# A change to a kernel

A Trainium2 kernel in raw Bass. Each change is traced through the code before it is run; then its result is given, and at the end why.

## The inputs

From the reference program:

~~~python
D_MODEL = 1024
BATCH = 1
SEQ = 512
DEPTH = 2
DEC_BATCH = 8
DEC_SEQ = 4
PAST_LEN = 4096
PAGE_SIZE = 128
N_MIXERS = 2
N_LRU = (DEPTH + 1) // 2
N_GDN = DEPTH // 2
CONV_W = 4
LRU_WIDTH = D_MODEL
LRU_BLOCKS = 4
LRU_BW = LRU_WIDTH // LRU_BLOCKS
LRU_C = 8.0
GDN_HEADS = 8
GDN_DK = 128
GDN_DV = 128
GDN_QK = GDN_HEADS * GDN_DK
GDN_VW = GDN_HEADS * GDN_DV
GDN_CONV_DIM = 2 * GDN_QK + GDN_VW
GDN_IN_DIM = GDN_CONV_DIM + GDN_VW + 2 * GDN_HEADS
GDN_CHUNK = 64
MEM_LEN = 256
XA_HEADS = 4
XA_HD = D_MODEL // XA_HEADS
D_FF = 3 * D_MODEL
N_EXPERTS = 8
TOP_K = 2
D_FF_EXPERT = D_FF // 2
DN_ALPHA = (2 * DEPTH) ** 0.25
DN_BETA = (8 * DEPTH) ** -0.25
LN_EPS = 1e-5
RMS_EPS = 1e-6
kernel_name = "hybrid_rglru_gdn_memxattn_decode_step"
~~~

The reference program's inputs, by name, type and shape:

~~~text
x_prompt: float32 [1, 512, 1024]
x_sample: float32 [8, 4, 1024]
mem_prompt: float32 [1, 256, 1024]
state_lru_h: float32 [1, 8, 1024]
state_lru_conv: float32 [1, 8, 3, 1024]
state_gdn_s: float32 [1, 8, 8, 128, 128]
state_gdn_conv: float32 [1, 8, 3, 3072]
cache_mem_k: float32 [2, 8, 256, 4, 256]
cache_mem_v: float32 [2, 8, 256, 4, 256]
ln_g: float32 [2, 3, 1024]
ln_b: float32 [2, 3, 1024]
xa_wq: float32 [2, 1024, 1024]
xa_wk: float32 [2, 1024, 1024]
xa_wv: float32 [2, 1024, 1024]
xa_wo: float32 [2, 1024, 1024]
lru_w_in: float32 [1, 1024, 2048]
lru_conv_w: float32 [1, 4, 1024]
lru_conv_b: float32 [1, 1024]
lru_gate_w: float32 [1, 4, 256, 512]
lru_gate_b: float32 [1, 4, 512]
lru_lambda: float32 [1, 1024]
lru_w_out: float32 [1, 1024, 1024]
gdn_w_in: float32 [1, 1024, 4112]
gdn_conv_w: float32 [1, 4, 3072]
gdn_a_log: float32 [1, 8]
gdn_dt_bias: float32 [1, 8]
gdn_norm_g: float32 [1, 128]
gdn_w_out: float32 [1, 1024, 1024]
ffn_w_gu: float32 [1, 1024, 6144]
ffn_w_down: float32 [1, 3072, 1024]
moe_router: float32 [1, 1024, 8]
moe_w_gu: float32 [1, 8, 1024, 3072]
moe_w_down: float32 [1, 8, 1536, 1024]
~~~

## The kernel

This version passes the check below. Parts that the changes do not touch are left out, as marked.

~~~python
import concourse.bass as bass
from concourse import mybir
from contextlib import ExitStack
P = 128
D, KT = 1024, 8
TP, NB, TS = 512, 8, 4
NS = NB * TS
T = TP + NS
HT = T // 2
CW, HIST = 4, 3
EXTP = HIST + TP
SEG = HIST + TS
# ... lines 13 to 16 left out
GH, C, NC = 8, 128, 4
NT = NC + 1
NE, FF, FT = 8, 1536, 12
HALVES = 2
# ... lines 21 to 28 stand in the diff
WIDE = 4
SPLITS = 4
TBANK = (5, 6, 7, 0, 1, 2, 3, 5, 6, 7)
EARLY = 3
BLK = 4
ALPHA = float((2 * NL) ** 0.25)
LRU_C = 8.0
RAW, SPLIT, PIECES = 4, 2, 4
RING, PAIRS = 3, NB
# ... lines 38 to 43 stand in the diff
    _in[_r % 2] += _n
    _out += _n
    IN_BY.append(_in[_r % 2])
    OUT_BY.append(_out)
_COLS = [("lcw", 8 * 4), ("lcb", 8), ("lgb", 16), ("lam", 8), ("h0", 64), ("lhist", 192),
         ("lng", 48), ("lnb", 48), ("gcw", 96), ("ng", 1), ("router", 64), ("wba", 128),
# ... lines 50 to 55 left out
_TABS = [("ident", 128), ("ones", 128), ("mincl", 128), ("levels", LEVELS * 128), ("smincl", 32), ("smask", NB)]
# ... lines 57 to 80 left out
    start, before = chain.base + chain.k, chain.total
# ... lines 82 to 95 left out
def trunk(nc, I, O):
    F, R = mybir.dt.float32, mybir.dt.float32r
    ALU, ACT, AX = mybir.AluOpType, mybir.ActivationFunctionType, mybir.AxisListType
    MUL, ADD, SUB = ALU.mult, ALU.add, ALU.subtract
    ds = bass.ds
    with ExitStack() as ctx:
# ... lines 102 to 108 left out
        flat = lambda v: v.rearrange("p a b -> p (a b)")
# ... lines 110 to 122 left out
        lnsq = sb("lnsq", [P, 2, T])
        lnr = sb("lnr", [P, T])
        ps = ctx.enter_context(nc.psum_tensor("ps", [P, 8, 512], F))
# ... lines 126 to 130 left out
        rows_y = nc.dram_tensor("rows_y", (ROWS, D), F, kind="Internal").ap()
# ... lines 132 to 146 left out
        def pc(name, a=0, b=None):
            lo, hi = PO[name]
            return par[:, lo + a:(hi if b is None else lo + b)]
# ... lines 150 to 152 left out
        ident, ones = tc("ident"), tc("ones")
# ... lines 154 to 163 left out
        ld_x, ld_par, ld_tab = sem("ld_x"), sem("ld_par"), sem("ld_tab")
# ... lines 165 to 187 left out
        r_pe, r_act, r_dve = sem("r_pe"), sem("r_act"), sem("r_dve")
# ... lines 189 to 195 left out
        m_sent, m_in, m_x, m_xe = sem("m_sent"), [sem("m_in0"), sem("m_in1")], sem("m_x"), sem("m_xe")
# ... lines 197 to 199 left out
        m_sum, SUM = lru_dve, 6 * BLK
# ... lines 201 to 204 left out
        m_silu, m_h, m_yt, m_tr, m_ye, m_out = (sem("m_silu"), sem("m_h"), sem("m_yt"), sem("m_tr"),
                                                sem("m_ye"), sem("m_out"))
        c_in_y, c_stat, c_rstd, c_norm, c_tr, c_ev = ([sem(f"c_in_y{t}") for t in range(NT)], sem("c_stat"),
                                                      sem("c_rstd"), sem("c_norm"), sem("c_tr"), sem("c_ev"))
# ... lines 209 to 277 left out
        A_p, A_pt = tk(4, MEM), tk(MT, TP)
        A_own = tk(KT, NB * NS)
        A_diag = A_own.rearrange("p g (b c) -> p g b c", b=NB)
        A_st = flat(A_pt).rearrange("p (a b) -> p a b", b=MEM)
# ... lines 282 to 284 left out
        own = bass.AP(A_own.tensor, A_own.offset, [A_own.ap[0], [NB * NS, KT], [NS + TS, NB], [1, TS]])
        crossed = ps[:, 3, 0:2 * P].rearrange("p (a h t) -> p h a t", a=2, h=XH)
        high, low = (v[:, :, TP:T].rearrange("p (h a) t -> p h a t", a=2) for v in (xh, xl))
# ... lines 288 to 290 left out
        R_i = tk(NT, 8).bitcast(mybir.dt.uint32)
        R_f, R_w, R_g, R_o, R_row = tk(NT, 8), tk(NT, 2), tk(NT, NE), tk(NT, NE), tk(T)
        R_over = tk(1).bitcast(mybir.dt.int32)
        R_sel, R_cum, R_sl, R_tmp = tk(NT + 1, 8), tk(NT + 1, 8), tk(NT, 8), tk(NT, 8)
# ... lines 295 to 298 left out
        R_at = tk(2, NT)
        R_slot = tk(2, NT).bitcast(mybir.dt.uint32)
        M_tri = tk(P)
        C_st, C_mv, C_rs, C_nb = tk(NT, 12), tk(NT, 2), tk(NT, 1), tk(NT, 1)
        M_half, M_sum, M_hf = tk(2, CMAX), tk(2, CMAX), tk(2, CMAX)
        tk(-(M_hf.offset - work[:, :].offset) % 8)
        M_x1 = tk(2 * KT * CMAX)
        M_hs = tk(2 * FT * CMAX)
# ... lines 307 to 312 stand in the diff
                return (moe_x0, moe_x1)[r % 2][:, 0:2 * KT * c].rearrange("p (k a c) -> p k a c", a=2, c=c)
            return (flat(x), M_x1)[r % 2][:, 0:KT * c].rearrange("p (k c) -> p k c", c=c)
        def hidden_of(r):
            c = CAPS[r]
            if r < WIDE:
# ... lines 318 to 320 left out
        T_x, M_in, M_y = tk(NT, D), [tk(2, D), tk(2, D)], tk(2, D)
        M_s, M_yt = tk(2, CMAX), tk(2, CMAX)
        tk = carve(moe_x, 2 * KT * T)
        Y_in = [(tk(D), tk(D)) for _ in range(NC)] + [(M_in[0][:, 0, :], M_in[0][:, 1, :])]
# ... lines 325 to 337 left out
        tk = carve(flat(x), KT * T)
# ... lines 339 to 345 left out
        G_spread = flat(G_t)
        spread = [G_spread[:, i * NB * NS:(i + 1) * NB * NS].rearrange("p (b c) -> p b c", b=NB) for i in range(2)]
        own_s = [bass.AP(v.tensor, v.offset, [v.ap[0], [NS + TS, NB], [1, TS]]) for v in spread]
        G_strips = [v[:, 0:2, :] for v in G_dt]
        G_sq, G_qg = lnsq[:, 0, :], lnsq[:, 1, :]
        G_ors = lnr
# ... lines 352 to 355 left out
        def _(sp):
            def load(t, offset, shift, lo=0, hi=RAW):
                for j in range(lo, hi):
# ... lines 359 to 362 left out
                    sp.dma_start(raw[:, j:j + 1, :, :], I["weights"][ds(t * RAW + (j + shift), 1)].rearrange(
# ... lines 364 to 370 left out
            def cache(l):
                for i in range(RING, PAIRS):
                    sp.wait_ge(c_used, PAIRS * l + i - RING + 1)
                    sp.dma_start(A_ring[i % RING], I["cache"][l, 2 * i:2 * i + 2].rearrange("i p c -> p i c")).then_inc(
# ... lines 375 to 377 left out
            sp.dma_start(x[:, :, :], I["xT"]).then_inc(ld_x, 16)
# ... lines 379 to 398 left out
            sp.wait_ge(r_dve, ORDER)
            held = [sp.value_load(R_ki[0:1, r:r + 1], min_val=0, max_val=NE - 1) for r in range(NE)]
            def expert_slot(n):
                r, q = divmod(n, 36)
                j = (S_MOE + n) % RAW
                sp.dma_start(raw[:, j:j + 1, :, :], I["weights"][ds(held[r] * 36 + (W_MOE + q), 1)].rearrange(
# ... lines 405 to 408 left out
            sp.wait_ge(r_dve, COUNTED)
# ... lines 410 to 414 left out
            with sp.Else():
                for n in range(RAW, NE * 36):
                    if n - RAW < WIDE * 36:
# ... lines 418 to 424 left out
        def _(pool):
            nc.gpsimd.memset(flat(lnsq)[:, 0:D], 0.0).then_inc(zeroed, 1)
            pool.wait_ge(ld_tab, 16)
            one_col = tc("ones", 0, 1).to_broadcast((P, KT * P // PIECES))
            def split(t, first, offset):
                for j in range(RAW):
# ... lines 431 to 433 left out
                    for q in range(PIECES):
                        k0, k1 = q * KT // PIECES, (q + 1) * KT // PIECES
                        nc.gpsimd.tensor_tensor(flat(h1[:, k0:k1]), flat(r1[:, k0:k1]), one_col, MUL).then_inc(pool_hi, 1)
                    for q in range(PIECES):
                        k0, k1 = q * KT // PIECES, (q + 1) * KT // PIECES
                        pool.wait_ge(pool_hi, PIECES * t * RAW + (PIECES * (j - offset) + q + 1))
                        low = nc.gpsimd.tensor_tensor(flat(l1[:, k0:k1]), flat(r1[:, k0:k1]), flat(h1[:, k0:k1]).bitcast(F), SUB)
# ... lines 441 to 454 left out
            pool.wait_ge(r_dve, COUNTED)
# ... lines 456 to 458 left out
            with pool.Else():
                pool.wait_ge(zero_st, 16 * ZEROS)
                pool.wait_ge(r_dve, SLOTTED)
                for tt in range(NT):
                    n = P if tt < NC else NS
                    pool.wait_ge(t_h, NT + tt + 1)
                    for m in range(2):
                        nc.gpsimd.indirect_dma_start(
                            out=rows_x, out_offset=bass.IndirectOffsetOnAxis(ap=R_slot[0:n, m, tt:tt + 1], axis=0),
                            in_=T_x[0:n, tt, :], in_offset=None).then_inc(m_sent, 16)
                pool.wait_ge(m_sent, 16 * 2 * NT)
                def fetch(r):
                    c, b = CAPS[r], BASE[r]
                    if r >= 2:
                        pool.wait_ge(m_x, r - 1)
# ... lines 474 to 476 left out
                def hidden_parts(r, f):
                    c, n = CAPS[r], r * FT + f
# ... lines 479 to 482 left out
                    nc.gpsimd.tensor_tensor(own[:, f, 1, :], M_hf[:, f % 2, 0:c], own[:, f, 0, :].bitcast(F), SUB).then_inc(m_hp, 1)
                for r in range(3):
                    fetch(r)
                for f in range(FT - 1):
                    hidden_parts(0, f)
                for r in range(NE):
                    c, b = CAPS[r], BASE[r]
# ... lines 490 to 495 stand in the diff
                        pool.dma_start(rows_y[b + P:b + c, :], M_y[2 * P - c:P, 1, :]).then_inc(m_out, 16)
                    if r + 3 < NE:
                        fetch(r + 3)
# ... lines 499 to 511 stand in the diff
            mm = nc.tensor.matmul
            def lin_steps(slot, direct, par_, i, ah, al, fresh=None, per=6, signals=(ln_xh, ln_xl)):
                pe.wait_ge(w_split, slot + (1 - direct))
                c = 0
# ... lines 516 to 566 left out
            def layer_norm(n):
# ... lines 568 to 575 left out
                for h in range(2):
                    last = mm(ps[:, 6 + h, 0:HT], ones, lnsq[:, 0, h * HT:(h + 1) * HT], start=True, stop=True)
                last.then_inc(ln_sum, 1)
                pe.wait_ge(z_sq, n + 1)
                for h in range(2):
                    last = mm(ps[:, 4 + h, 0:HT], ones, lnsq[:, 1, h * HT:(h + 1) * HT], start=True, stop=True)
# ... lines 582 to 585 left out
            def last_norm(n):
                pe.wait_ge(z_sum, n + 1)
                for h in range(2):
                    last = mm(ps[:, 4 + h, 0:HT], ones, lnsq[:, 0, h * HT:(h + 1) * HT], start=True, stop=True)
                last.then_inc(ln_sum, 1)
                for k in range(KT):
                    pe.wait_ge(ln_sq, k + 1)
                    for h in range(2):
                        last = mm(ps[:, 6 + h, 0:HT], ones, lnsq[:, k % 2, h * HT:(h + 1) * HT],
# ... lines 595 to 880 left out
            def head(h):
# ... lines 882 to 890 left out
                nc.tensor.transpose(ps[0:NS, 7, 320:320 + NS], G_sbl[0:NS, :], ident[0:NS, 0:NS]).then_inc(d_pt, 1)
# ... lines 892 to 966 left out
            for v in range(1, LEVELS):
                last = nc.tensor.transpose(ps[:, 5 + v // 4, (v % 4) * P:(v % 4 + 1) * P], tc("levels", v * P, (v + 1) * P), ident)
# ... lines 969 to 985 left out
            def turn_tokens(lo, hi):
                for i in range(lo, hi):
                    hf, tt = divmod(i, NT)
# ... lines 989 to 991 left out
                    for k in range(4):
                        last = nc.tensor.transpose(ps[0:w, TBANK[i], k * P:(k + 1) * P], x[:, 4 * hf + k, tt * P:tt * P + w], ident)
                    last.then_inc(t_tr, 1)
            for k in range(KT):
                pe.wait_ge(ln_x, KT * 4 + k + 1)
                for tt in range(NT):
                    n = P if tt < NC else NS
                    last = mm(ps[0:n, tt, 0:NE], x[:, k, tt * P:tt * P + n], pc("router", 8 * k, 8 * k + 8),
                              start=(k == 0), stop=(k == KT - 1))
                if k == KT - 1:
                    last.then_inc(r_pe, 1)
# ... lines 1003 to 1005 left out
            pe.wait_ge(r_dve, LOADED)
            turn_tokens(EARLY, EARLY + 4)
            pe.wait_ge(r_act, TRIANGLE)
            pe.wait_ge(r_dve, CHOSEN)
            mm(ps[:, 4, 0:(NT + 1) * 8], M_tri, R_sel.rearrange("p a b -> p (a b)"), start=True, stop=False)
            mm(ps[:, 4, 0:(NT + 1) * 8], ones, R_cum.rearrange("p a b -> p (a b)"), start=False, stop=True).then_inc(r_pe, 1)
            turn_tokens(EARLY + 4, 2 * NT)
            def expert_rows(r):
                c = CAPS[r]
                pe.wait_ge(m_in[r % 2], IN_BY[r])
                if r:
                    pe.wait_ge(m_ye, KT * (r - 1))
                for k in range(KT):
                    o = (k % 2) * CMAX
                    last = nc.tensor.transpose(ps[:, 4 + k // 2, o:o + P], M_in[r % 2][:, 0, k * P:(k + 1) * P], ident)
                    if c > P:
                        last = nc.tensor.transpose(ps[:, 4 + k // 2, o + c - P:o + c], M_in[r % 2][:, 1, k * P:(k + 1) * P], ident)
                last.then_inc(m_x, 1)
            def turn(r, d):
                c = CAPS[r]
                pe.wait_ge(m_yt, KT * r + d + 1)
                if d >= 2:
                    pe.wait_ge(m_ye, KT * r + d - 1)
                elif d == 0 and r + 1 < NE:
                    if r + 1 < WIDE:
                        pe.wait_ge(m_xl, XL + KT // 2 * (r + 2))
                    else:
                        pe.wait_ge(m_xe, KT // 2 * (r + 2))
                last = nc.tensor.transpose(ps[:, 4 + d % 2, 0:P], M_yt[:, d % 2, 0:P], ident)
# ... lines 1035 to 1040 stand in the diff
                pe.wait_ge(m_xe, KT // 2 * (r + 1))
                for q in range(24):
                    slot, g, j = e36 + q, q // 4, q % 4
                    if j % 2 == 0:
                        ge(pe, m_h, (r - WIDE) * FT + g * 2 + (j // 2 - 1))
                    if r == WIDE and q in (0, 2):
# ... lines 1047 to 1049 left out
                        last = mm(ps[:, j // 2, (j % 2) * c:(j % 2 + 1) * c], raw[:, slot % RAW, k, :], own[:, k, :],
                                  start=(k == 0), stop=(k == KT - 1))
                    last.then_inc(w_used, 1)
                    if q == 1 and r == WIDE:
# ... lines 1054 to 1059 stand in the diff
                for q in range(KT * FT):
                    d, f = divmod(q, FT)
                    slot, k = e36 + 24 + q // KT, q % KT
                    if k == 0:
# ... lines 1064 to 1077 left out
            def wide_expert(r):
                own, hid, base = rows_of(r), hidden_of(r), r * 36
                pe.wait_ge(m_xl, XL + KT // 2 * (r + 1))
                for q in range(24):
                    f, j = q // 2, q % 2
                    if j == 0:
                        if r or f >= 2:
                            pe.wait_ge(m_sum, SUM + r * FT + f - 1)
# ... lines 1086 to 1095 left out
                for q in range(KT * FT):
# ... lines 1097 to 1100 left out
                    if q == 0:
                        pe.wait_ge(m_sum, SUM + r * FT + FT - 1)
                    elif f == 0 and d == 2:
                        pe.wait_ge(m_sum, SUM + r * FT + FT)
# ... lines 1105 to 1113 left out
            pe.wait_ge(r_dve, COUNTED)
            over = pe.value_load(R_over[0:1, 0:1], min_val=0, max_val=1)
            with pe.If(over > 0):
                pe.wait_ge(r_dve, GATES)
                for tt in range(NC):
                    nc.tensor.transpose(ps[0:NE, 5, tt * P:(tt + 1) * P], R_gp[:, tt, :], ident)
                nc.tensor.transpose(ps[0:NE, 6, 0:NS], R_gp[0:NS, NC, :], ident[0:NS, 0:NS]).then_inc(r_pe, 1)
                pe.wait_ge(r_row, 2)
                experts(NE, S_MOE, 32, HALVES, 5)
                pe.wait_ge(f_y, KT * (HALVES + NE))
                last_norm(5)
            with pe.Else():
                expert_rows(0)
# ... lines 1127 to 1134 stand in the diff
                        if tt >= 2:
                            pe.wait_ge(c_ev, 2 * (tt - 2) + hf + 1)
                        for k in range(4):
                            last = nc.tensor.transpose(ps[:, b, k * P:k * P + n], T_x[0:n, tt, (4 * hf + k) * P:(4 * hf + k + 1) * P],
                                                       ident[0:n, 0:n])
                        last.then_inc(c_tr, 1)
            pe.end_ifs()
        @nc_block.scalar
        def _(act):
            A = nc.scalar.activation
            s = Serial(act, act_chain)
            act.dma_start(A_mem, I["memT"].rearrange("p (a b) -> p a b", b=MEM)).then_inc(mem_in, 16)
            act.wait_ge(mem_in, 16)
            act.dma_start(tab[:, :], I["tables"]).then_inc(ld_tab, 16)
            act.dma_start(par[:, :], I["params"]).then_inc(ld_par, 16)
            lgw = I["lru_gate"]
# ... lines 1151 to 1164 left out
            act.wait_ge(ld_x, 16)
# ... lines 1166 to 1172 left out
            for i in range(ZEROS):
                n = min(P, ROWS - i * P)
                act.dma_start(rows_x[i * P:i * P + n, :], flat(lnsq)[0:n, 0:D]).then_inc(zero_st, 16)
            act.wait_ge(ld_par, 16)
            act.wait_ge(ld_tab, 16)
            def squares(n):
                act.preload_act_table_set("natural_log_exp_and_others")
                for t in range(KT):
# ... lines 1181 to 1186 left out
                    s(A(lnr[:, :] if t else lnsq[:, 1, :], x[:, t, :], ACT.Square), z_pw, KT * n + t + 1)
            def upper(n, k):
                act.wait_ge(ln_n, n * KT + k + 1)
                s(A(xh[:, k, :], x[:, k, :], ACT.Identity, bias=pc("lnb", n * 8 + k, n * 8 + k + 1),
                    scale=pc("lng", n * 8 + k, n * 8 + k + 1)), ln_xh, n * KT + k + 1)
            def result(n, k):
                act.wait_ge(ln_n, n * KT + k + 1)
                s(A(x[:, k, :], x[:, k, :], ACT.Identity, bias=pc("lnb", n * 8 + k, n * 8 + k + 1),
                    scale=pc("lng", n * 8 + k, n * 8 + k + 1)), ln_x, n * KT + k + 1)
            def layer_norm(n):
                lo, hi = KV1_AT[n] if n in KV1_AT else (0, 0)
                act.wait_ge(ln_sum, n + 1)
                s(A(two(lnsq[:, 0, :]), pair(3), ACT.Square, scale=D ** -0.5), z_mean, n + 1)
# ... lines 1200 to 1202 left out
                s(A(lnr[:, :], lnr[:, :], ACT.Ln, bias=pc("eps5"), scale=1.0 / D))
                s(A(lnr[:, :], lnr[:, :], ACT.Exp, scale=-0.5), ln_std, n + 1)
# ... lines 1205 to 1214 left out
            def last_norm(n):
                act.preload_act_table_set("natural_log_exp_and_others")
                for k in range(KT):
# ... lines 1218 to 1220 left out
                    s(A(lnsq[:, k % 2, :], x[:, k, :], ACT.Square), ln_sq, k + 1)
                act.wait_ge(ln_var, n + KT)
                s(A(two(lnr[:, :]), pair(3), ACT.Ln, bias=pc("eps5"), scale=1.0 / D))
                s(A(lnr[:, :], lnr[:, :], ACT.Exp, scale=-0.5), ln_std, n + 1)
# ... lines 1225 to 1232 left out
            def piece(l, i):
                act.dma_start(A_ring[i], I["cache"][l, 2 * i:2 * i + 2].rearrange("i p c -> p i c")).then_inc(c_in[i], 16)
# ... lines 1235 to 1295 left out
            def sigmoid(b):
                ge(act, lru_dve, 6 * (b - 1) + 6)
                for g in range(4):
                    act.wait_ge(lru_gate_full, 4 * b + g + 1)
                    dst = (L_r, L_i)[g // 2]
# ... lines 1301 to 1384 left out
            def rows(h):
                ge(act, d_at, h)
                for r, dst in enumerate((G_gc, G_be)):
                    act.dma_start(dst, I["scratch"][r, h:h + 1, :].to_broadcast((P, T))).then_inc(d_row, 16)
            def history(h):
                ge(act, d_conv, 3 * (h - 1) + 1)
                act.dma_start(G_hist, I["gdn_hist"][h].rearrange("p (a b) -> p a b", a=3)).then_inc(d_hist, 16)
# ... lines 1392 to 1411 left out
            def state_in(h):
                ge(act, d_sout, 32 * h)
                act.dma_start(G_s0, I["gdn_s0"][h].rearrange("p (a b) -> p a b", a=NB)).then_inc(d_s0, 16)
# ... lines 1415 to 1435 left out
            for r in range(2):
                act.dma_start(I["scratch"][r], B_r[r][0:GH, :]).then_inc(row_st, 16)
# ... lines 1438 to 1523 left out
            act.dma_start(A_mem, I["memT"].rearrange("p (a b) -> p a b", b=MEM)).then_inc(mem_in, 16)
# ... lines 1525 to 1528 left out
            for i in range(RING):
                piece(1, i)
            attention(1)
            act.wait_ge(out_done, 128)
# ... lines 1533 to 1538 stand in the diff
                act.wait_ge(t_tr, i + 1)
                s(A(T_x[0:w, tt, 512 * hf:512 * hf + 512], ps[0:w, TBANK[i], :], ACT.Copy), t_h, i + 1)
            act.wait_ge(r_dve, DIFFERENCE)
            s(A(R_w[:, :, 0:1], R_w[:, :, 0:1], ACT.Exp), r_act, EXPONENT)
            def expert_rows(r):
                c = CAPS[r]
                act.wait_ge(m_x, r + 1)
                own = rows_of(r)
                for i in range(KT // 2):
                    s(A(own[:, 2 * i:2 * i + 2, 0, :] if r < WIDE else own[:, 2 * i:2 * i + 2, :],
                        ps[:, 4 + i, 0:2 * CMAX].rearrange("p (a b) -> p a b", b=CMAX)[:, :, 0:c], ACT.Copy),
                      m_xe, KT // 2 * r + i + 1)
            def evict(r, d):
# ... lines 1552 to 1556 left out
                s(A(M_yt[:, d % 2, 0:CAPS[r]], ps[:, 2 + d % 2, 0:CAPS[r]], ACT.Copy), m_yt, r * KT + d + 1)
            def expert(r):
                c, e12, e36 = CAPS[r], r * FT, S_MOE + r * 36
                for f in range(FT):
                    act.wait_ge(w_used, e36 + 2 * f + 2)
                    ge(act, m_h, e12 - WIDE * FT + f - 1)
# ... lines 1563 to 1567 left out
            def high_weights(n):
                if n < WIDE * 36:
# ... lines 1570 to 1573 left out
            def wide_expert(r):
                c, e12, base = CAPS[r], r * FT, r * 36
                own = hidden_of(r)
                for f in range(FT):
# ... lines 1578 to 1584 left out
                    act.wait_ge(m_sum, SUM + e12 + f + 1)
# ... lines 1586 to 1600 left out
                        s(A(M_half[:, d % 2, 0:c], ps[:, d % 4, c:2 * c], ACT.Copy), m_half, HALF + r * PER + FT + d + 1)
                        d += 1
                    high_weights(base + n + SPLITS)
            act.wait_ge(r_dve, COUNTED)
# ... lines 1605 to 1617 stand in the diff
                    s(A(xh[:, k, :], x[:, k, :], ACT.Copy), ln_xh, KT * (NLN - 2) + k + 1)
                act.wait_ge(r_row, 2)
                act.dma_start(I["scratch"][0], R_row[0:NE, :]).then_inc(row_st, 16)
                act.wait_ge(row_st, 48)
                def gate_row(e, first):
                    if not first:
                        act.wait_ge(f_h, (e + HALVES) * FT)
                    act.dma_start(F_g, I["scratch"][0, ds(e, 1), :].to_broadcast((P, T))).then_inc(g_in, 16)
# ... lines 1626 to 1638 left out
            with act.Else():
# ... lines 1640 to 1643 left out
                for r in range(NE):
                    (wide_expert if r < WIDE else expert)(r)
                act.preload_act_table_set("natural_log_exp_and_others")
                for tt in range(NT):
                    n = P if tt < NC else NS
                    act.wait_ge(c_stat, tt + 1)
                    s(A(C_rs[0:n, tt, :], C_mv[0:n, tt, 1:2], ACT.Ln, bias=pc("eps5")[0:n, :]))
# ... lines 1651 to 1656 left out
        def _(dve):
            V = nc.vector
            s = Serial(dve, dve_chain)
            def split_low(dst, src, hi, sm, val):
                s(V.tensor_tensor(dst, src, hi.bitcast(F), SUB), sm, val)
# ... lines 1662 to 1666 left out
            def layer_norm(n):
                def centre(k):
                    s(V.scalar_tensor_tensor(two(x[:, k, :]), pair(3), -1.0 / D, two(x[:, k, :]), MUL, ADD))
# ... lines 1670 to 1672 left out
                s(V.tensor_tensor(two(lnr[:, :]), pair(2), two(lnsq[:, 0, :]), SUB))
                s(V.tensor_scalar(lnr[:, :], lnr[:, :], 0.0, None, ALU.max), z_var, n + 1)
                centre(1)
                dve.wait_ge(ln_std, n + 1)
                for k in range(KT):
                    if k >= 2:
                        centre(k)
                    s(V.tensor_tensor(x[:, k, :], x[:, k, :], lnr[:, :], MUL), ln_n, n * KT + k + 1)
# ... lines 1681 to 1684 left out
            def last_norm(n):
# ... lines 1686 to 1688 left out
                for k in range(KT):
                    s(V.scalar_tensor_tensor(two(x[:, k, :]), pair(2), -1.0 / D, two(x[:, k, :]), MUL, ADD), ln_d, k + 1)
                dve.wait_ge(ln_std, n + 1)
                for k in range(KT):
                    s(V.tensor_tensor(x[:, k, :], x[:, k, :], lnr[:, :], MUL), ln_n, n * KT + k + 1)
            def add_tile(t, n):
                if t:
                    s(V.tensor_tensor(lnsq[:, 0, :], x[:, 0, :] if t == 1 else lnsq[:, 0, :], x[:, t, :], ADD),
                      *((z_sum, n + 1) if t == KT - 1 else ()))
            def add_square(t, n):
                if t:
                    dve.wait_ge(z_pw, KT * n + t + 1)
                    add = V.tensor_tensor(lnsq[:, 1, :], lnsq[:, 1, :], lnr[:, :], ADD)
                    s(add, *((z_acc, (KT - 2) * n + t) if t < KT - 1 else (z_sq, n + 1)))
            def residual(slot, n):
                done = (0, 1, 1, 2, 3)[n]
                for t in range(8):
                    if n == 3:
                        s(V.tensor_tensor(x[:, t, :], xh[:, t, :].bitcast(F), xl[:, t, :].bitcast(F), ADD))
# ... lines 1708 to 1972 left out
            def head(h):
# ... lines 1974 to 2023 left out
                for c in range(NC):
                    dve.wait_ge(d_o, h * NC + (c + 1))
                    if c:
                        s(V.scalar_tensor_tensor(G_s[:, c % 2, :], G_s[:, (c + 1) % 2, :], G_eg[:, p, c * P + P - 1:c * P + P],
                                                 ps[:, 4, c * P:(c + 1) * P], MUL, ADD), d_s, h * NC + (c + 1))
# ... lines 2029 to 2051 left out
            for r in range(NE):
                s(V.memset(R_limit[:, r:r + 1], 8.0 * CAPS[r]))
                s(V.memset(R_base[:, r:r + 1], BASE[r] - 1.0))
# ... lines 2055 to 2060 left out
            dve.wait_ge(r_pe, LOGITS)
            s(V.tensor_copy(R_l[:, 0:NC, :], ps[:, 0:NC, 0:NE]))
            s(V.tensor_copy(R_l[0:NS, NC, :], ps[0:NS, NC, 0:NE]), r_dve, LOADED)
            for tt in range(NT):
                s(V.max(R_m[:, tt, :], R_l[:, tt, :]))
                s(V.max_index(R_i[:, tt, :], R_m[:, tt, :], R_l[:, tt, :]))
            s(V.tensor_tensor(R_w[:, :, 0:1], R_m[:, :, 1:2], R_m[:, :, 0:1], SUB), r_dve, DIFFERENCE)
            s(V.tensor_copy(R_f, R_i))
            iob = pc("iota").unsqueeze(1).to_broadcast((P, NT, 8))
            for m, dst in ((0, R_g), (1, R_o)):
                s(V.tensor_tensor(dst, iob, R_f[:, :, m:m + 1].to_broadcast((P, NT, 8)), ALU.is_equal))
            s(V.tensor_tensor(R_sel[:, 0:NC, :], R_g[:, 0:NC, :], R_o[:, 0:NC, :], ADD))
            s(V.tensor_tensor(R_sel[0:NS, NC, :], R_g[0:NS, NC, :], R_o[0:NS, NC, :], ADD))
            s(V.tensor_copy(R_cum[:, 1, :], R_sel[:, 0, :]))
            for u in range(1, NT):
                s(V.tensor_tensor(R_cum[:, u + 1, :], R_cum[:, u, :], R_sel[:, u, :], ADD), *((r_dve, CHOSEN) if u == NT - 1 else ()))
            dve.wait_ge(r_pe, RANKS)
            s(V.scalar_tensor_tensor(R_key, ps[:, 4, NT * 8:(NT + 1) * 8], 8.0, pc("iota"), MUL, SUB))
            s(V.max(R_km, R_key))
            s(V.max_index(R_ki, R_km, R_key), r_dve, ORDER)
            s(V.tensor_tensor(R_ov, R_km, R_limit, ALU.is_gt))
            s(V.tensor_reduce(R_over, R_ov, AX.X, ALU.max), r_dve, COUNTED)
            s(V.tensor_copy(R_kf, R_ki))
            s(V.tensor_tensor(R_perm, R_kf.unsqueeze(1).to_broadcast((P, NE, 8)),
                              pc("iota").unsqueeze(2).to_broadcast((P, NE, 8)), ALU.is_equal))
            s(V.tensor_tensor(R_pb, R_perm, R_base.unsqueeze(1).to_broadcast((P, NE, 8)), MUL))
            s(V.tensor_reduce(R_start, R_pb, AX.X, ADD))
            s(V.tensor_tensor(R_sl[:, 0:NC, :], ps[:, 4, 0:NC * 8].rearrange("p (a b) -> p a b", b=8),
                              R_start.unsqueeze(1).to_broadcast((P, NC, 8)), ADD))
            s(V.tensor_tensor(R_sl[0:NS, NC, :], ps[0:NS, 4, NC * 8:NT * 8], R_start[0:NS, :], ADD))
            for m, src in ((0, R_g), (1, R_o)):
                s(V.tensor_tensor(R_tmp, R_sl, src, MUL))
                s(V.tensor_reduce(R_at[:, m, :], R_tmp, AX.X, ADD))
            s(V.tensor_copy(R_slot, R_at), r_dve, SLOTTED)
            dve.wait_ge(r_act, EXPONENT)
# ... lines 2096 to 2101 stand in the diff
                if d == 0 and r:
                    dve.wait_ge(m_out, OUT_BY[r - 1])
                s(V.tensor_copy(M_y[:, 0:n, d * P:(d + 1) * P], ps[:, 4 + d % 2, 0:n * P].rearrange("p (a b) -> p a b", b=P)),
                  m_ye, r * KT + d + 1)
            def expert(r):
                c, e12, own = CAPS[r], r * FT, hidden_of(r)
                for f in range(FT):
                    dve.wait_ge(m_silu, e12 + f + 1)
                    s(V.tensor_tensor(own[:, f, :], M_s[:, f % 2, 0:c], ps[:, f % 2, c:2 * c], MUL), m_h, e12 - WIDE * FT + f + 1)
                    if f == 0 and r == WIDE:
# ... lines 2112 to 2117 stand in the diff
                if n < WIDE * 36:
                    slot = S_MOE + n
                    dve.wait_ge(m_wh, WH + n + 1)
                    s(V.tensor_tensor(moe_wl[:, n % SPLITS], raw[:, slot % RAW], moe_wh[:, n % SPLITS].bitcast(F), SUB), m_wl, WL + n + 1)
            def low_rows(r):
                if r < WIDE:
                    c, own = CAPS[r], rows_of(r)
                    for i in range(KT // 2):
                        dve.wait_ge(m_xe, KT // 2 * r + i + 1)
                        s(V.tensor_tensor(own[:, 2 * i:2 * i + 2, 1, :],
                                          ps[:, 4 + i, 0:2 * CMAX].rearrange("p (a b) -> p a b", b=CMAX)[:, :, 0:c],
                                          own[:, 2 * i:2 * i + 2, 0, :].bitcast(F), SUB), m_xl, XL + KT // 2 * r + i + 1)
            def wide_expert(r):
                c, e12, base = CAPS[r], r * FT, r * 36
                own = hidden_of(r)
                for f in range(FT):
# ... lines 2134 to 2137 left out
                    s(V.tensor_tensor(M_sum[:, :, 0:c], ps[:, 2 * (f % 2):2 * (f % 2) + 2, 0:c], M_half[:, :, 0:c], ADD), m_sum, SUM + e12 + f + 1)
# ... lines 2139 to 2150 left out
                s(V.tensor_tensor(own[:, f, 1, :], M_hf[:, f % 2, 0:c], own[:, f, 0, :].bitcast(F), SUB), m_hp, HP0 + 2 * (e12 + f + 1))
# ... lines 2152 to 2156 left out
                for n in range(24, 36):
                    if d < KT and n + 1 == 24 + ((d + 1) * FT + KT - 1) // KT:
# ... lines 2159 to 2163 left out
                        s(V.tensor_tensor(M_yt[:, d % 2, 0:c], ps[:, d % 4, 0:c], M_half[:, d % 2, 0:c], ADD), m_yt, r * KT + d + 1)
# ... lines 2165 to 2169 left out
            with dve.If(over > 0):
# ... lines 2171 to 2173 left out
                for m, dst in ((0, R_g), (1, R_o)):
                    s(V.tensor_tensor(dst, dst, R_w[:, :, 1 - m:2 - m].to_broadcast((P, NT, NE)), MUL))
                s(V.tensor_tensor(R_g, R_g, R_o, ADD))
                for tt in range(NT):
                    s(V.tensor_tensor(R_mix[:, tt, :].rearrange("p (r e) -> p r e", e=NE),
                                      R_perm.rearrange("p e r -> p r e"),
                                      R_g[:, tt, :].unsqueeze(1).to_broadcast((P, NE, NE)), MUL))
                s(V.tensor_reduce(R_gp, R_mix.rearrange("p t (r e) -> p t r e", e=NE), AX.X, ADD), r_dve, GATES)
                dve.wait_ge(r_pe, TURNED)
                s(V.tensor_copy(R_row[0:NE, 0:TP], ps[0:NE, 5, :]), r_row, 1)
                s(V.tensor_copy(R_row[0:NE, TP:T], ps[0:NE, 6, 0:NS]), r_row, 2)
                experts(NE, S_MOE, HALVES, True, 5)
# ... lines 2186 to 2193 stand in the diff
                    if r == WIDE:
                        dve.wait_ge(m_sent, 16 * 2 * NT)
                        for tt in range(NT):
                            n = P if tt < NC else NS
                            s(V.tensor_scalar(T_x[0:n, tt, :], T_x[0:n, tt, :], ALPHA, None, MUL))
# ... lines 2199 to 2208 stand in the diff
                def normalise(tt):
                    n = P if tt < NC else NS
# ... lines 2211 to 2216 stand in the diff
                        statistics(tt + 1)
# ... lines 2218 to 2223 stand in the diff
    import numpy as np
    import concourse.bacc as bacc
    from concourse.bass_utils import run_bass_kernel_spmd as run
    g = {k: np.asarray(v) for k, v in inputs.items()}
# ... lines 2228 to 2264 left out
    put("lng", g["ln_g"].reshape(NLN, KT, P).transpose(2, 0, 1))
    put("lnb", g["ln_b"].reshape(NLN, KT, P).transpose(2, 0, 1))
# ... lines 2267 to 2277 left out
    tab[:, TO["ident"][0]:TO["ident"][1]] = i == j
# ... lines 2279 to 2290 left out
    ins = {
        "xT": feat(np.concatenate([g["x_prompt"].reshape(TP, D), g["x_sample"].reshape(NS, D)], 0)),
        "weights": weights, "params": par, "tables": tab, "lru_gate": gw,
        "places": np.broadcast_to(np.arange(CAP, dtype=np.float32), (P, CAP)),
# ... lines 2295 to 2305 left out
    I = {k: nc.dram_tensor(k, v.shape, f32, kind="ExternalInput").ap() for k, v in ins.items()}
    O = {k: nc.dram_tensor("out_" + k, v, f32, kind="ExternalOutput").ap() for k, v in outs.items()}
    I["scratch"] = nc.dram_tensor("scratch", (2, GH, T), f32, kind="Internal").ap()
    trunk(nc, I, O)
# ... lines 2310 to 2322 left out
~~~

## The check

Each version is built for the chip and then run in the instruction-level simulator with its race detector on. The run must end, and the outputs must be finite and agree with the reference within bounds. A version can fail by a data race, a semaphore race, a deadlock, NaN or inf, wrong values, a read of memory that it has not written, or a refusal by the build. The simulator fills memory that was never written with NaN and refuses most reads of bytes that still belong to an earlier tile.

## Change 1, to the kernel above

~~~diff
--- before.py
+++ after.py
@@ -21,8 +21,8 @@
 KV1_AT = {0: (0, 4), 1: (4, 8), 2: (8, 12), 3: (12, 16)}
 LEVELS = 7
 SLEVELS = 2
-CAP = 192
 CAPS = (208, 192, 168, 160, 144, 136, 128, 128)
+CAP = max(CAPS)
 CMAX = max(CAPS)
 BASE = tuple(sum(CAPS[:r]) for r in range(8))
 ROWS = sum(CAPS)
@@ -38,6 +38,7 @@
 SLOTS = 16 + 8 + 4 * 8 + HALVES * 36 + GH * 4 + 8 + 4 * 8 + NE * 36
 NEG = -1.0e30
 ZEROS = -(-ROWS // P)
+SHARED, SHARED_T = 6, 2
 IN_BY, OUT_BY, _in, _out = [], [], [0, 0], 0
 for _r in range(NE):
     _n = 16 * (2 if CAPS[_r] > P else 1)
@@ -307,6 +308,12 @@
         moe_x0 = nc.alloc_sbuf_tensor_at("moe_x0", [P, 2 * KT * CMAX], R, offset=base_x)
         moe_x1 = nc.alloc_sbuf_tensor_at("moe_x1", [P, 2 * KT * CMAX], R, offset=base_work + 4 * (M_x1.offset - work[:, :].offset))
         moe_hs = nc.alloc_sbuf_tensor_at("moe_hs", [P, 2 * FT * CMAX], R, offset=base_work + 4 * (M_hs.offset - work[:, :].offset))
+        IOTA = flat(lnsq)[:, 6 * P:6 * P + CAP]
+        Z_share = flat(lnsq)[:, 0:NT * P].rearrange("p (t c) -> p t c", c=P)
+        Z_tmp = flat(lnsq)[:, NT * P:NT * P + P]
+        Z_turned = lnr
+        Z_at, Z_w, Z_wl = R_g.rearrange("p a b -> p (a b)")[:, 0:2 * NT].rearrange("p (m t) -> p m t", m=2), R_f.rearrange("p a b -> p (a b)")[:, 0:2 * NT].rearrange("p (m t) -> p m t", m=2), R_o.rearrange("p a b -> p (a b)")[:, 0:2 * NT].rearrange("p (m t) -> p m t", m=2)
+        Z_slot = R_i.rearrange("p a b -> p (a b)")[:, 0:2 * NT].rearrange("p (m t) -> p m t", m=2)
         def rows_of(r):
             c = CAPS[r]
             if r < WIDE:
@@ -490,6 +497,8 @@
                     if r + 1 < WIDE:
                         for f in range(2):
                             hidden_parts(r + 1, f)
+                    if r == NE - 1:
+                        continue
                     pool.wait_ge(m_ye, KT * (r + 1))
                     pool.dma_start(rows_y[b:b + P, :], M_y[:, 0, :]).then_inc(m_out, 16)
                     if c > P:
@@ -499,13 +508,14 @@
                     if r + 1 < WIDE:
                         for f in range(2, FT - 1):
                             hidden_parts(r + 1, f)
-                pool.wait_ge(m_out, OUT_BY[NE - 1])
+                pool.wait_ge(m_x, NE)
+                pool.wait_ge(m_out, OUT_BY[NE - 2])
                 for tt in range(NT):
                     n = P if tt < NC else NS
                     for m in range(2):
                         nc.gpsimd.indirect_dma_start(
                             out=Y_in[tt][m][0:n, :], out_offset=None, in_=rows_y,
-                            in_offset=bass.IndirectOffsetOnAxis(ap=R_slot[0:n, m, tt:tt + 1], axis=0)).then_inc(c_in_y[tt], 16)
+                            in_offset=bass.IndirectOffsetOnAxis(ap=Z_slot[0:n, m, tt:tt + 1], axis=0)).then_inc(c_in_y[tt], 16)
             pool.end_ifs()
         @nc_block.tensor
         def _(pe):
@@ -1035,6 +1045,21 @@
                 if c > P:
                     last = nc.tensor.transpose(ps[:, 4 + d % 2, P:2 * P], M_yt[:, d % 2, c - P:c], ident)
                 last.then_inc(m_tr, 1)
+            def turn_shares():
+                pe.wait_ge(r_dve, SHARED + 1)
+                pe.wait_ge(m_xe, KT // 2 * NE)
+                for tt in range(NT):
+                    n = P if tt < NC else NS
+                    last = nc.tensor.transpose(ps[:, 6 + tt // NC, (tt % NC) * P:(tt % NC) * P + n], Z_share[0:n, tt, :], ident[0:n, 0:n])
+                last.then_inc(r_pe, 1)
+            def last_products(tt):
+                n = P if tt < NC else NS
+                for hf in range(2):
+                    if tt >= 2:
+                        pe.wait_ge(c_stat, tt - 1)
+                    last = mm(ps[0:n, 4 + 2 * (tt % 2) + hf, :], Z_turned[:, tt * P:tt * P + n], M_y[:, 0, 512 * hf:512 * hf + 512],
+                              start=True, stop=True)
+                last.then_inc(r_pe, 1)
             def expert(r):
                 c, e12, e36 = CAPS[r], r * FT, S_MOE + r * 36
                 own, hid = rows_of(r), hidden_of(r)
@@ -1054,6 +1079,8 @@
                         turn(r - 1, KT - 2)
                     if q == 3 and r:
                         turn(r - 1, KT - 1)
+                    if q == 5 and r == NE - 1:
+                        turn_shares()
                 if r + 1 < NE:
                     expert_rows(r + 1)
                 pe.wait_ge(m_h, (r - WIDE + 1) * FT)
@@ -1127,8 +1154,14 @@
                 for r in range(NE):
                     (wide_expert if r < WIDE else expert)(r)
                 turn(NE - 1, KT - 1)
+                pe.wait_ge(r_dve, SHARED + 2)
+                pe.wait_ge(m_ye, KT * NE)
+                last_products(0)
+                last_products(1)
                 for tt in range(NT):
                     n = P if tt < NC else NS
+                    if tt + 2 < NT:
+                        last_products(tt + 2)
                     pe.wait_ge(c_norm, tt + 1)
                     for hf in range(2):
                         b = 2 * (tt % 2) + hf
@@ -1533,6 +1566,7 @@
             s(A(M_tri, tc("mincl"), ACT.Exp), r_act, TRIANGLE)
             squares(4)
             layer_norm(4)
+            act.dma_start(IOTA, I["places"]).then_inc(ld_x, 16)
             for i in range(2 * NT):
                 hf, tt = divmod(i, NT)
                 w = P if tt < NC else NS
@@ -1605,13 +1639,15 @@
             over = act.value_load(R_over[0:1, 0:1], min_val=0, max_val=1)
             def columns(tt):
                 n = P if tt < NC else NS
-                for hf in range(2):
+                for hf in range(2 if tt < NC - 1 else 1):
                     act.wait_ge(c_tr, 2 * tt + hf + 1)
                     for i in range(4):
                         k = 4 * hf + i
                         s(A(x[:, k, tt * P:tt * P + n], ps[:, 2 * (tt % 2) + hf, i * P:i * P + n], ACT.Identity,
                             bias=pc("lnb", 40 + k, 41 + k), scale=pc("lng", 40 + k, 41 + k)),
                           *((c_ev, 2 * tt + hf + 1) if i == 3 else ()))
+                if tt >= NC - 1:
+                    act.wait_ge(m_sum, SUM + WIDE * FT + tt - NC + 2)
                 act.dma_start(O["y"][:, :, tt * P:tt * P + n], x[:, :, tt * P:tt * P + n]).then_inc(out_done, 16)
             with act.If(over > 0):
                 for k in range(KT):
@@ -2096,6 +2132,27 @@
             s(V.tensor_scalar(R_w[:, :, 1:2], R_w[:, :, 0:1], 1.0, None, ADD))
             s(V.reciprocal(R_w[:, :, 1:2], R_w[:, :, 1:2]))
             s(V.tensor_tensor(R_w[:, :, 0:1], R_w[:, :, 0:1], R_w[:, :, 1:2], MUL))
+            def combine(tt):
+                n = P if tt < NC else NS
+                z = T_x[0:n, tt, :]
+                dve.wait_ge(c_in_y[tt], 32)
+                for m in range(2):
+                    s(V.scalar_tensor_tensor(z, Y_in[tt][m][0:n, :], Z_w[0:n, m, tt:tt + 1], z, MUL, ADD))
+            def shares():
+                rw = R_w.rearrange("p t m -> p m t")
+                for m in range(2):
+                    s(V.tensor_scalar(Z_at[:, m, :], R_at[:, m, :], float(BASE[NE - 1]), None, SUB))
+                    s(V.tensor_scalar(Z_wl[:, m, :], Z_at[:, m, :], 0.0, None, ALU.is_ge))
+                    s(V.tensor_tensor(Z_wl[:, m, :], Z_wl[:, m, :], rw[:, 1 - m, :], MUL))
+                    s(V.tensor_tensor(Z_w[:, m, :], rw[:, 1 - m, :], Z_wl[:, m, :], SUB))
+                    s(V.tensor_scalar(R_tmp.rearrange("p a b -> p (a b)")[:, m * NT:(m + 1) * NT], R_at[:, m, :], BASE[NE - 1] - 1.0, None, ALU.min))
+                s(V.tensor_copy(Z_slot, R_tmp.rearrange("p a b -> p (a b)")[:, 0:2 * NT].rearrange("p (m t) -> p m t", m=2)))
+                for tt in range(NT):
+                    n = P if tt < NC else NS
+                    for m, dst in ((0, Z_share[0:n, tt, :]), (1, Z_tmp[0:n, :])):
+                        s(V.tensor_scalar(dst, IOTA[0:n, 0:P], Z_at[0:n, m, tt:tt + 1], Z_wl[0:n, m, tt:tt + 1], ALU.is_equal, MUL))
+                    s(V.tensor_tensor(Z_share[0:n, tt, :], Z_share[0:n, tt, :], Z_tmp[0:n, :], ADD),
+                      *((r_dve, SHARED + 1) if tt == NT - 1 else ()))
             def turned(r, d):
                 n = 2 if CAPS[r] > P else 1
                 dve.wait_ge(m_tr, r * KT + d + 1)
@@ -2112,6 +2169,12 @@
                         turned(r - 1, KT - 2)
                     if f == 1 and r:
                         turned(r - 1, KT - 1)
+                    if r == NE - 1 and f == 4:
+                        dve.wait_ge(r_pe, SHARED_T + 1)
+                        s(V.tensor_copy(Z_turned[:, 0:TP], ps[:, 6, :]))
+                        s(V.tensor_copy(Z_turned[:, TP:T], ps[:, 7, 0:NS]), r_dve, SHARED + 2)
+                    if r == NE - 1 and f >= FT - NT:
+                        combine(f - (FT - NT))
                 for d in range(KT - 1):
                     turned(r, d)
             def low_weights(n):
@@ -2186,8 +2249,10 @@
                 last_norm(5)
             with dve.Else():
                 s = Serial(dve, dve_chain2)
+                dve.wait_ge(ld_x, 32)
                 for n in range(SPLITS):
                     low_weights(n)
+                shares()
                 low_rows(0)
                 for r in range(NE):
                     (wide_expert if r < WIDE else expert)(r)
@@ -2199,10 +2264,9 @@
                 turned(NE - 1, KT - 1)
                 def statistics(tt):
                     n = P if tt < NC else NS
-                    z = T_x[0:n, tt, :]
-                    dve.wait_ge(c_in_y[tt], 32)
-                    for m in range(2):
-                        s(V.scalar_tensor_tensor(z, Y_in[tt][m][0:n, :], R_w[0:n, tt, 1 - m:2 - m], z, MUL, ADD))
+                    dve.wait_ge(r_pe, SHARED_T + tt + 2)
+                    z = T_x[0:n, tt, :].rearrange("p (a b) -> p a b", b=512)
+                    s(V.tensor_tensor(z, z, ps[0:n, 4 + 2 * (tt % 2):6 + 2 * (tt % 2), :], ADD))
                     for i in range(2):
                         s(V.bn_stats(C_st[0:n, tt, 6 * i:6 * i + 6], T_x[0:n, tt, 512 * i:512 * i + 512]))
                     s(V.bn_aggr(C_mv[0:n, tt, :], C_st[0:n, tt, :]), c_stat, tt + 1)
@@ -2211,6 +2275,14 @@
                     dve.wait_ge(c_rstd, tt + 1)
                     s(V.tensor_scalar(T_x[0:n, tt, :], T_x[0:n, tt, :], C_mv[0:n, tt, 0:1], C_rs[0:n, tt, :], SUB, MUL),
                       c_norm, tt + 1)
+                def half_columns(tt):
+                    n = P if tt < NC else NS
+                    dve.wait_ge(c_tr, 2 * tt + 2)
+                    for i in range(4):
+                        k = 4 + i
+                        s(V.tensor_scalar(x[:, k, tt * P:tt * P + n], ps[:, 2 * (tt % 2) + 1, i * P:i * P + n],
+                                          pc("lng", 40 + k, 41 + k), pc("lnb", 40 + k, 41 + k), MUL, ADD),
+                          *((m_sum, SUM + WIDE * FT + tt - NC + 2) if i == 3 else ()))
                 statistics(0)
                 for tt in range(NT):
                     if tt + 1 < NC:
@@ -2218,6 +2290,8 @@
                     normalise(tt)
                     if tt + 1 == NC:
                         statistics(NC)
+                half_columns(NC - 1)
+                half_columns(NC)
             dve.end_ifs()
 N_OUT = 2 + 2 * NL + 2 + NT
 def kernel(**inputs):
~~~

### Trace

1. The diff, in order.
   - `CAP` goes from 192 to `max(CAPS)` = 208. It sizes the `places` input and `IOTA`.
   - `SHARED, SHARED_T = 6, 2` are offsets into `r_dve` and `r_pe`.
   - New views: `IOTA`, `Z_share`, `Z_tmp` in `lnsq`; `Z_turned` is `lnr`; `Z_at`, `Z_w`, `Z_wl`, `Z_slot` lie in `R_g`, `R_f`, `R_o`, `R_i`.
   - Pool: no row store for expert 7, a wait `m_x` ≥ 8, `OUT_BY[6]` in place of `OUT_BY[7]`, and gather indices from `Z_slot`.
   - PE: `turn_shares` (banks 6, 7) and `last_products` (banks 4 to 7), both on `r_pe`.
   - ACT: an `IOTA` load on `ld_x`; `columns` does one half for tt = 3, 4, then waits on `m_sum`.
   - DVE: `combine`, `shares`, the `Z_turned` copies, `statistics` from PSUM, `half_columns`.

2. Extents. `lnsq` holds 2·544 = 1088 words. `Z_share` takes 0..639, `Z_tmp` 640..767, `IOTA` 768..975. They are disjoint and inside. `Z_turned` needs 512+32 = 544, which is `lnr` exactly. Each R tile has 40 words and 2·NT = 10 are used.

3. Are the reused bytes dead? DVE last reads `R_g`, `R_o` for `R_tmp`, and `R_i` for `R_f`, both earlier on its serial chain. `GATES` reads `R_g` only in the other branch. `lnsq` and `lnr` belong to layer norm 4. The `IOTA` load is issued after ACT's `layer_norm(4)`, whose `ln_std` depends on the sums over `lnsq`. DVE has `dve.wait_ge(ld_x, 32)`, and the printed first load gives 16, so 32 means both landed in full. The overflow branch rewrites `lnsq` with no printed wait for this load; that matters only if `over` is 1.

4. Arithmetic of `shares`. BASE[7] = 208+192+168+160+144+136+128 = 1136. `R_at` is base − 1 plus an inclusive rank, so an expert-7 token has `Z_at` 0..127, which `IOTA[:, 0:P]` covers. Other tokens are negative and match nothing. `Z_wl` is the weight or 0; `Z_w = w - Z_wl` is exactly the opposite. `Z_slot` clamps to row 1135, the last row of expert 6, whose 128 rows are all stored, so the zero weight meets a written value. The column `rw[:, 1 - m, :]` matches the removed `R_w[0:n, tt, 1 - m:2 - m]`.

5. Counts. `r_dve` signals in order are LOADED, DIFFERENCE, CHOSEN, ORDER, COUNTED, SLOTTED: six. `shares` makes 7, the `Z_turned` copy 8. `r_pe` is 2 after RANKS, `turn_shares` makes 3, `last_products(tt)` makes tt+4. `statistics` waits `SHARED_T + tt + 2` = tt+4. All agree.

6. Can Pool gather while expert 7 still uses the memory? `Y_in[4]` is `M_in[0]`, last read by the transposes for expert 6, and `pool.wait_ge(m_x, NE)` follows them. `Y_in[0..3]` lie in `moe_x`; the lines naming its other tenants are left out. If these are the wide-expert weight splits, PE finished them before the eighth `m_x`, since the Trainium skill says matmuls start and complete in program order. `rows_y` is complete at `OUT_BY[6]`, a full count. `Z_slot` is ordered by `m_ye`, which DVE raises after `shares`.

7. Does `combine` deadlock? DVE reaches it in expert 7 at f = 7..11 for tt = 0..4. The gathers need `m_x` = 8, issued by `expert_rows(7)` during expert 6, and the stores for expert 6, which need `m_ye` = 56. That comes from `turned(6, 7)` at f == 1 of expert 7. It precedes f = 7, so no cycle. `T_x` was scaled under `if r == WIDE`, before expert 7, after `m_sent`.

8. `turn_shares` at q = 5 of expert 7. Banks 6 and 7 last held that expert's rows, and `pe.wait_ge(m_xe, KT // 2 * NE)` says ACT has copied them. The projections use banks 0, 1, the outputs 2, 3, the turns 4, 5. Transposes 0..3 fill bank 6 columns 0..511 and the last fills bank 7 columns 0..31. DVE copies at f == 4 after `r_pe` ≥ 3. PE's q = 5 needs nothing from DVE's f = 4.

9. `last_products`. Both operands are fp32 over 128 slot partitions; the output is [n, 512], one bank. `m_ye` ≥ 64 means `M_y` is full and banks 4, 5 are read out; `r_dve` ≥ 8 frees 6 and 7. With expert 7's store gone, nothing reads `M_y` by DMA. Products 2, 3, 4 wait `c_stat` 1, 2, 3, which release banks 4/5, 6/7, 4/5. The `statistics` add has one PSUM input, legal on VectorE.

10. The tail, by hand. DVE runs statistics 0, 1, normalise 0, statistics 2, normalise 1, statistics 3, normalise 2, normalise 3, statistics 4, normalise 4, then `half_columns(3)`, `half_columns(4)`. Statistics 2 needs PE's product 2, which needs `c_stat` 1. Statistics 3 needs product 3, behind `c_norm` 1, already given. Product 4 needs `c_stat` 3 and sits behind `c_norm` 2, given before `normalise(2)`. PE closes.

11. Does ACT close? `columns(3)` now waits for `m_sum` = SUM+49, raised by DVE after `normalise(4)`, which needs `c_rstd` 5 from ACT. If ACT ran `columns(3)` before the fifth `c_rstd` it would hang. The call sites (1651 to 1656) are left out. With columns one iteration behind, `c_rstd` 5 comes first and the wait is met. The printed lines do not decide it, and they show no hang.

12. `c_ev`. ACT gives 2+2+2+1+1 = 8, while `columns(4)` names 9. PE's highest wait is 2·2+1+1 = 6, from three full columns, so the skipped count starves no printed wait. Whether `Serial` checks the number is left out. `m_hp` is raised by Pool and DVE in turn with such numbers, which makes a simple per-engine count check unlikely.

13. Banks in `half_columns`: DVE reads bank 3 for tt = 3 and bank 1 for tt = 4, ACT reads 2 and 0. The waits `c_tr` ≥ 8 and ≥ 10 put DVE after PE's writes. PE's tt = 4 transposes go to 0 and 1, behind `c_ev` 5 and 6, so they never meet bank 3. `m_sum` ended the wide experts at SUM+48, so 49 and 50 are new, with DVE alone raising them. The output DMA waits for both halves of `x`. `tensor_scalar` applies scale then bias, as the activation did.

14. Weighing. No fault is established. The riskiest new access is the early gather into `Y_in`, closed by `pool.wait_ge(m_x, NE)` with `OUT_BY[NE - 2]`. The remaining doubt is the unseen order of `columns` against `c_rstd`, a possible hang. The forecast is a pass.

Verdict before the run: it passes the check (chance of passing: 77 in 100).

### Result

The version deadlocked.

~~~text
DeadlockException: Deadlock detected!
simulate(): machine quiescent with 5 timeline(s) still parked — deadlock:
  The program has branches, so an instruction said to be still to come may never run.
  Core 0: ACT is stuck at I-25610 (EventSemaphore, just before kernel.py:1651): c_ev (Sem198) is 8 and must be >= 9. Everything found on this core that adds to it has run; ACT I-25608 (Activation, kernel.py:1646) is the last in program order.
  Core 0: PL is stuck at I-30673 (EventSemaphore, just after kernel.py:516): barrier_Pool_Activation_PE_DVE_SP_gather (Sem96) is 2 and must be >= 4. ACT I-30664 (Drain, just after kernel.py:1651) would add 1, but comes 3 instructions after I-25610, where ACT is stuck; 1 more instruction would add to it.
  Core 0: SP is stuck at I-30659 (UnconditionalBranch, just after kernel.py:411): out_done (Sem115) is 192 and must be >= 208. ACT I-25611 (DMACopy, kernel.py:1651) would add 16, but comes 1 instruction after I-25610, where ACT is stuck.
  Core 0: DVE is stuck at I-30669 (EventSemaphore, just after kernel.py:2283): barrier_Pool_Activation_PE_DVE_SP_release (Sem97) is 0 and must be >= 1. PL I-30674 (EventSemaphore) would add 4, but comes 1 instruction after I-30673, where PL is stuck.
  Core 0: PE is stuck at I-30667 (EventSemaphore, just after kernel.py:1171): barrier_Pool_Activation_PE_DVE_SP_release (Sem97) is 0 and must be >= 1. PL I-30674 (EventSemaphore) would add 4, but comes 1 instruction after I-30673, where PL is stuck.
~~~

## Trying a fix

Step 12 found the mismatch: ACT's `c_ev` reaches 8, while `columns(4)` names 9. The message shows ACT waiting for that 9 before the last output DMA, likely a wait derived by `Serial`. The repair is to name 8 there; adding an increment would misstate the evictions.

~~~diff
--- before.py
+++ after.py
@@ -1646,5 +1646,5 @@
                         s(A(x[:, k, tt * P:tt * P + n], ps[:, 2 * (tt % 2) + hf, i * P:i * P + n], ACT.Identity,
                             bias=pc("lnb", 40 + k, 41 + k), scale=pc("lng", 40 + k, 41 + k)),
-                          *((c_ev, 2 * tt + hf + 1) if i == 3 else ()))
+                          *((c_ev, 2 * tt + hf + (1 if tt < NC else 0)) if i == 3 else ()))
                 if tt >= NC - 1:
                     act.wait_ge(m_sum, SUM + WIDE * FT + tt - NC + 2)
~~~

The named values become 1 to 6, then 7 for tt = 3 and 8 for tt = 4, one per increment. PE waits for at most 6 and is unaffected. The last DMA then raises `out_done` to 208, which frees SP and the closing barrier. DVE had already finished both `half_columns`, so the `m_sum` waits are met. Wrong values, compared only after the run ends, remain the main risk, and a pass is likely. Chance of passing: 88 in 100.

The patched version passed the check.

The run confirms that naming 8 at tt = 4 lets the kernel end, race-free and within bounds; the patched version was not run on a chip. It cures the fault: the wait on `c_ev` stays and is met by the last activation that the final `O["y"]` DMA reads. No part of the change is given up. That `Serial` derives the wait is a guess at left-out lines, marked "likely".

## Why change 1 failed

The rule, from code and message: the value given with a signal must equal the increments issued so far, because the engine itself may later wait for it. The formula `2 * tt + hf + 1` assumes two halves for every earlier tile. Before the change `columns` ran `for hf in range(2)` for each tile, which kept it true to the end. With one half at tt = 3 the value named there is still right, and the first false one comes at tt = 4.

A chip would hang too, since the wait is an instruction of the program and nothing left can raise the semaphore; the Trainium skill's page on debugging hangs lists unsatisfiable semaphore waits as a cause.

The trace in hindsight. Step 12 had the mismatch in hand. It then asked only about PE's waits and assumed the number was otherwise idle, calling a check "unlikely" because Pool and DVE share `m_hp`. That proves nothing: a number counting both engines' increments can still be waited for. The step is also wrong that both engines give such numbers: Pool's printed signal is a plain `.then_inc(m_hp, 1)`, and of the two only DVE hands a number to `s`.

Printed code pointed the other way. `act.dma_start(O["y"]...)` reads `x` just written by ACT, and no printed wait orders the two. The value handed to `s` is the natural source of that order; it serves no purpose as an increment, since the counts step by one.

Step 14 then omitted the mismatch and named another doubt. That doubt, step 11, is answered by the first run: ACT had reached the last output DMA and DVE had finished, so the `m_sum` and `c_rstd` order held. The patched version passed with that order unchanged.

To carry over. When a change moves part of a loop's signalled work to another engine, recount the semaphore after every remaining trip and compare it with each value still named at the signal. Where the helper or a later instruction may wait for the named value, one above the count that the semaphore ever reaches is a wait that cannot be met, and one below the count reached at that signal can let the wait pass before the result is written. A later DMA on that engine with no other printed wait for the result is a sign that the value is waited for.
